# A change to a kernel

A Trainium2 kernel in raw Bass. Each change is traced through the code before it is run; then its result is given, and at the end why.

## The inputs

From the reference program:

~~~python
D_MODEL = 1024
BATCH = 1
SEQ = 1024
DEPTH = 1
DEC_BATCH = 8
DEC_SEQ = 1
PAST_LEN = 8192
PAGE_SIZE = 128
HEAD_DIM = 64
DSA_GROUPS = ((128, 1), (512, 4), (2048, 16))
DSA_HG = 4
DSA_NG = len(DSA_GROUPS)
DSA_HEADS = DSA_HG * DSA_NG
DSA_OUT = DSA_HG * HEAD_DIM
MLA_HEADS = 8
MLA_NOPE = 64
MLA_ROPE = 32
MLA_V = 64
MLA_Q_LORA = 384
MLA_KV_LORA = 256
MLA_ROW = MLA_KV_LORA + MLA_ROPE
MLA_OUT = MLA_HEADS * MLA_V
MLA_SCALE = (MLA_NOPE + MLA_ROPE) ** -0.5
ROPE_THETA = 10000.0
MEM_TOKENS = 256
MEM_HEADS = 4
MEM_HEAD_DIM = 64
MEM_WIDTH = MEM_HEADS * MEM_HEAD_DIM
D_FF = 4 * D_MODEL
REL_BUCKETS = 32
REL_MAX_DIST = 2048
EPS = 1e-6
Q_BLOCK = 128
IN_SIZES = (DSA_HEADS * HEAD_DIM,) * 3 + (MLA_Q_LORA, MLA_KV_LORA, MLA_ROPE, D_MODEL, D_MODEL)
IN_WIDTH = sum(IN_SIZES)
kernel_name = 'hybrid_dilated_mla_memory_decoder_step'
~~~

The reference program's inputs, by name, type and shape:

~~~text
x_prompt: float32 [1, 1024, 1024]
x_sample: float32 [8, 1, 1024]
mem_prompt: float32 [1, 256, 1024]
cache_dsa_w128: float32 [1, 8, 128, 2, 4, 64]
cache_dsa_w512: float32 [1, 8, 512, 2, 4, 64]
cache_dsa_w2048: float32 [1, 8, 2048, 2, 4, 64]
cache_mla: float32 [1, 640, 128, 288]
cache_mem_kv: float32 [1, 8, 256, 2, 4, 64]
page_table: int32 [8, 64]
rel_bias: float32 [32, 12]
g_mix: float32 [1, 1024]
w_in: float32 [1, 1024, 5024]
g_q: float32 [1, 384]
w_uq: float32 [1, 384, 768]
g_kv: float32 [1, 256]
w_uk: float32 [1, 256, 8, 64]
w_uv: float32 [1, 256, 8, 64]
w_pa: float32 [1, 256, 1024]
w_pb: float32 [1, 512, 1024]
w_o: float32 [1, 1024, 1024]
g_cross: float32 [1, 1024]
g_mem: float32 [1, 1024]
w_cq: float32 [1, 1024, 256]
w_ckv: float32 [1, 1024, 512]
w_co: float32 [1, 256, 1024]
g_mlp: float32 [1, 1024]
w_up: float32 [1, 1024, 4096]
w_down: float32 [1, 4096, 1024]
g_final: float32 [1024]
~~~

## The kernel

This version passes the check below. Parts that the changes do not touch are left out, as marked.

~~~python
from contextlib import ExitStack
import numpy as np
import concourse.bass as bass
from concourse import mybir
F32 = mybir.dt.float32
F32R = mybir.dt.float32r
I32 = mybir.dt.int32
ALU = mybir.AluOpType
ACT = mybir.ActivationFunctionType
AX_X = mybir.AxisListType.X
P = 128
D = 1024
# ... lines 13 to 24 left out
HD = 64
TAPS = 128
GW = HG * HD
DSA_W = NG * GW
# ... lines 29 to 32 left out
H = 8
NOPE, ROPE, VD = 64, 32, 64
# ... lines 35 to 60 left out
        self.eng, self.sem, self.n = eng, sem, 0
# ... lines 62 to 74 left out
def class_tiles():
    units = []
    for g, (w, d) in enumerate(GROUPS):
# ... lines 78 to 87 left out
def stage_dsa(nc, ins, outs, dsa, top, sem, sb, ps, mats, ones, qkvT, oaT, obT, rel_scr, rec_scr, s_out,
              n_out, ident_n):
    units = class_tiles()
    NUN = len(units)
# ... lines 92 to 97 left out
    kvt = sb(smp, "s_kv_tile", [P, NG * NB, GW])
    kv_in = [sem(f"s_kv_in{f}") for f in range(2)]
    HB = NB // 2
    def load_taps(sp, f, which):
        for g, (w, d) in enumerate(GROUPS):
# ... lines 103 to 106 left out
    with nc.Block() as block:
# ... lines 108 to 119 left out
        def _(sp):
# ... lines 121 to 123 left out
            for g, (w, _d) in enumerate(GROUPS):
                for which in range(2):
                    sp.dma_start(outs[f"s_dsa_w{w}"][0, :, w - 1, which].rearrange("b h d -> b (h d)"),
                                 skv[:, 1 + which, g * GW:(g + 1) * GW]).then_inc(s_kept, 16)
    with ExitStack() as st:
        NK = 4
        ROWS = NB * HG
        prod = sb(st, "s_prod", [P, NG, GW])
# ... lines 132 to 146 left out
        with nc.Block() as block:
# ... lines 148 to 158 left out
            def _(pe):
# ... lines 160 to 184 left out
                last.then_inc(diag_spread, 1)
                pe.wait_ge(pd_ready, 1)
                pe.wait_ge(p_copied, 1)
                for c in range(2):
                    for g in range(NG):
                        nc.tensor.matmul(ps[:, 7, c * ROWS:(c + 1) * ROWS],
                                         skv[:, 2, g * GW + c * P:g * GW + (c + 1) * P], pd[:, g, :],
                                         start=(g == 0 and c == 0), stop=False, skip_group_check=True)
                for f in range(2):
                    pe.wait_ge(kv_in[f], 16 * 2 * NG)
                for c in range(2):
                    for b in range(NB):
                        for g in range(NG):
                            last = nc.tensor.matmul(ps[:, 7, c * ROWS + b * HG:c * ROWS + (b + 1) * HG],
                                                    kvt[:, g * NB + b, c * P:(c + 1) * P],
                                                    ptk[:, g, b * HG:(b + 1) * HG], start=False,
                                                    stop=(c == 1 and b == NB - 1 and g == NG - 1),
                                                    skip_group_check=True)
                last.then_inc(s_summed, 1)
            @block.scalar
            def _(act):
                act.wait_ge(maxed, 1)
                nc.scalar.activation(sfull[:].rearrange("p g n -> p (g n)"), sfull[:].rearrange("p g n -> p (g n)"),
                                     ACT.Exp, bias=stat[:, 1:2], accum_out=stat[:, 2:3]).then_inc(s_exp, 1)
            @block.vector
            def _(dve):
                link = Link(dve, own)
                link(nc.vector.tensor_tensor(qk[:], qkvT[:, Q0:Q0 + 2 * NG, SEQ:T], qkvT[:, K0:K0 + 2 * NG, SEQ:T],
                                             ALU.mult))
                for j in range(2 * NG):
                    last = nc.vector.tensor_tensor(
                        qkm[:, j], sub(qk[:, j, 0:1], [1, NB], [0, HG]),
                        sub(hm[:, (j % 2) * HG:(j % 2) * HG + 1], [0, NB], [1, HG]), ALU.mult)
                last.then_inc(masked, 1)
                for b in range(NB):
                    dve.wait_ge(q_spread, b + 1)
                    dve.wait_ge(kv_in[b // HB], 16 * NG)
                    nc.vector.tensor_tensor(prod[:], sub(kvt[:, b, 0:1], [NB * GW, NG], [1, GW]),
                                            sub(ps[:, 2 * (b % 2), 0:1], [GW, NG], [1, GW]), ALU.mult).then_inc(q_used, 1)
                    dve.wait_ge(q_used, b + 1)
                    nc.vector.tensor_reduce(sc[:, :, b, :], prod[:].rearrange("p g (h d) -> p g h d", h=HG),
                                            AX_X, ALU.add).then_inc(k_used, 1)
                    dve.wait_ge(k_used, b + 1)
                nc.vector.tensor_copy(stat[:, 3:4], ones[0:ROWS, 0:1]).then_inc(tapped, 1)
                dve.wait_ge(s_turned, 1)
                dve.wait_ge(bias_in, 16 * NB)
                nc.vector.scalar_tensor_tensor(out=sfull[:, :, 0:TAPS], in0=ps[0:ROWS, 4, 0:3 * P].rearrange("p (g n) -> p g n", g=NG),
                                               scalar=HD ** -0.5, in1=sbias[:, :, 0:TAPS], op0=ALU.mult, op1=ALU.add)
                link(nc.vector.scalar_tensor_tensor(out=sfull[:, :, TAPS:TAPS + 1],
                                                    in0=ps[0:ROWS, 4, 384:384 + NG].rearrange("p (g n) -> p g n", n=1),
                                                    scalar=HD ** -0.5, in1=sbias[:, :, TAPS:TAPS + 1], op0=ALU.mult, op1=ALU.add))
                link(nc.vector.tensor_reduce(stat[:, 0:1], sfull[:].rearrange("p g n -> p (g n)"), AX_X, ALU.max))
                nc.vector.tensor_scalar(stat[:, 1:2], stat[:, 0:1], -1.0, None, ALU.mult).then_inc(maxed, 1)
                dve.wait_ge(s_exp, 1)
                link(nc.vector.reciprocal(stat[:, 3:4], stat[:, 2:3]))
                nc.vector.tensor_scalar(sfull[:], sfull[:], stat[:, 3:4], None, ALU.mult).then_inc(normed, 1)
                dve.wait_ge(normed, 1)
                for g in range(NG):
                    last = nc.vector.tensor_scalar(pnew[:, g, :], mats[0:ROWS, C_E:C_E + NB], sfull[:, g, TAPS:TAPS + 1], None,
                                                   ALU.mult)
                last.then_inc(diag_made, 1)
                dve.wait_ge(p_turned, 1)
                nc.vector.tensor_copy(ptk[:].rearrange("p g n -> p (g n)"), ps[:, 5, 0:NG * ROWS]).then_inc(p_copied, 1)
                dve.wait_ge(diag_spread, 1)
                nc.vector.tensor_copy(pd[:].rearrange("p g n -> p (g n)"), ps[0:NB, 6, 0:NG * ROWS]).then_inc(pd_ready, 1)
                dve.wait_ge(s_summed, 1)
                for h in range(HG):
                    part = slice(HD * (h % 2), HD * (h % 2) + HD)
                    nc.vector.tensor_copy(oaT[part, h // 2, SEQ:T],
                                          sub(ps[part, 7, (h // 2) * ROWS + h:(h // 2) * ROWS + h + 1], [HG, NB]))
    smp.close()
    vtok = sb(dsa, "vtok", [P, NUN, GW])
    tabs = ExitStack()
    tab01 = sb(tabs, "tab01", [P, 2, HG, 2 * P])
    tab2 = sb(tabs, "tab2", [P, HG, P])
    sc = sb(tabs, "dsa_sc", [P, 2, HG, 2 * P])
    pt = obT[:].rearrange("p c t -> p (c t)")[:, 0:2 * HG * 2 * P].rearrange("p (s h k n) -> p s h k n", s=2, h=HG, k=2)
    tab_in, flipped = sem("tab_in"), sem("tab_flipped")
    def rel_rows(g, start, n):
        a = rel_scr[g * HG:g * HG + 1, start:start + 1]
# ... lines 265 to 271 stand in the diff
        kunits = [u for u, (g, i, *_r) in enumerate(units) if stored(g, i)]
        def rows_of(g, i, which):
            w, d = GROUPS[g]
            buf = outs[f"p_dsa_w{w}"][0, 0][:, which].rearrange("r h d -> r (h d)")
            if g == 0:
                return buf
            if g == 1:
                return buf.rearrange("(n r) f -> r n f", r=d)[i // 2]
            return buf.rearrange("(n r) f -> r n f", r=d // 2)[i]
        with nc.Block() as block:
# ... lines 282 to 295 stand in the diff
                pe.wait_ge(tab_in, 16 * 3)
                for n in range(4):
                    nc.tensor.matmul(ps[:, 2 + n, :], flip, sc[:, n // 2, 2 * (n % 2):2 * (n % 2) + 2, :].rearrange("p h n -> p (h n)"),
                                     start=True, stop=True).then_inc(flipped, 1)
# ... lines 300 to 305 stand in the diff
                                         ps[:, 2 + 2 * g:4 + 2 * g, :].rearrange("p a n -> p (a n)"), ACT.Copy)
                act.wait_ge(flipped, 5)
# ... lines 308 to 320 stand in the diff
                    sp.dma_start(sc[:, g], rel_rows(g, 0, 2 * P)).then_inc(tab_in, 16)
                sp.dma_start(pt[:, 0, :, 0, :], rel_rows(3, P, P)).then_inc(tab_in, 16)
                for n, u in enumerate(kunits):
                    g, i = units[u][:2]
# ... lines 325 to 330 stand in the diff
    with ExitStack() as st:
        rec = sb(st, "dsa_rec", [P, 4, GW + 2 * HG])
        negm = sb(st, "dsa_negm", [P, 2, HG])
        scored, biased, own = sem("dsa_scored"), sem("dsa_biased"), sem("dsa_own")
        maxed, probs, turned = sem("dsa_maxed"), sem("dsa_probs"), sem("dsa_turned")
        pt_a, pt_v, summed, recd = sem("dsa_pt_a"), sem("dsa_pt_v"), sem("dsa_summed"), sem("dsa_recd")
        rec_out = [sem(f"rec_out{s}") for s in range(4)]
        with nc.Block() as block:
            @block.sync
            def _(sp):
                for u, (g, i, q, _prev, d) in enumerate(units):
                    sp.wait_ge(recd, u + 1)
                    if g == 0:
                        dst = rec_scr[i * P:(i + 1) * P, g, :]
                    elif g == 1:
                        dst = rec_scr[:, g, :].rearrange("(n r) f -> r n f", r=d)[i // 2, (i % 2) * P:(i % 2 + 1) * P]
                    else:
                        dst = rec_scr[:, g, :].rearrange("(n r) f -> r n f", r=d // 2)[i]
                    sp.dma_start(dst, rec[:, u % 4, :]).then_inc(rec_out[u % 4], 16)
                for s in range(4):
                    sp.wait_ge(rec_out[s], 16 * NUN // 4)
            @block.tensor
            def _(pe):
                def score(u):
                    g, i, (base, dims), prev, d = units[u]
                    if u >= 2:
                        pe.wait_ge(biased, u - 1)
                    kb, kd = (base - P * d, [[d, 2 * P]]) if prev else (base, dims)
                    n = 2 * P if prev else P
                    for h in range(HG):
                        part = slice(HD * (h % 2), HD * (h % 2) + HD)
                        last = nc.tensor.matmul(
                            ps[:, 2 * (u % 2) + h % 2, (h // 2) * 256:(h // 2) * 256 + n],
                            pick(Q0 + 2 * g + h // 2, part, base, dims),
                            pick(K0 + 2 * g + h // 2, part, kb, kd), start=True, stop=True)
                    last.then_inc(scored, 1)
                def turn(u):
                    prev = units[u][3]
                    pe.wait_ge(probs, u + 1)
                    if u >= 1:
                        pe.wait_ge(pt_a, u)
                        pe.wait_ge(pt_v, u)
                    for h in range(HG):
                        for kt in range(2 if prev else 1):
                            last = nc.tensor.transpose(ps[:, 4 + h // 2, (h % 2) * 256 + kt * P:(h % 2) * 256 + (kt + 1) * P],
                                                       sc[:, u % 2, h, kt * P:(kt + 1) * P], ident)
                    last.then_inc(turned, 1)
                def apply(u):
                    prev = units[u][3]
                    pe.wait_ge(pt_a, u + 1)
                    pe.wait_ge(pt_v, u + 1)
                    if u >= 2:
                        pe.wait_ge(recd, u - 1)
                    for h in range(HG):
                        nk = 2 if prev else 1
                        for kt in range(nk):
                            v = vtok[:, u - (nk - 1) + kt, h * HD:(h + 1) * HD]
                            last = nc.tensor.matmul(ps[:, 6 + u % 2, h * HD:(h + 1) * HD], pt[:, u % 2, h, kt, :], v,
                                                    start=(kt == 0), stop=(kt == nk - 1))
                    last.then_inc(summed, 1)
                score(0)
                for u in range(NUN + 1):
                    if u + 1 < NUN:
                        score(u + 1)
                    if u < NUN:
                        turn(u)
                    if u >= 1:
                        apply(u - 1)
            @block.scalar
            def _(act):
                def exps(u):
                    n = 2 * P if units[u][3] else P
                    act.wait_ge(maxed, u + 1)
                    for h in range(HG):
                        last = nc.scalar.activation(sc[:, u % 2, h, 0:n], sc[:, u % 2, h, 0:n], ACT.Exp,
                                                    bias=negm[:, u % 2, h:h + 1],
                                                    accum_out=rec[:, u % 4, GW + HG + h:GW + HG + h + 1])
                    last.then_inc(probs, 1)
                exps(0)
                for u in range(NUN):
                    if u + 1 < NUN:
                        exps(u + 1)
                    act.wait_ge(turned, u + 1)
# ... lines 414 to 416 left out
                    nc.scalar.activation(pt[:, u % 2, 2:4, 0:k, :],
                                         ps[:, 5, :].rearrange("p (h k n) -> p h k n", h=2, k=2)[:, :, 0:k, :],
                                         ACT.Copy).then_inc(pt_a, 1)
            @block.vector
            def _(dve):
                link = Link(dve, own)
                def front(u):
# ... lines 424 to 427 left out
                    if u >= 2:
                        dve.wait_ge(turned, u - 1)
# ... lines 430 to 438 left out
                    link(nc.vector.tensor_reduce(rec[:, u % 4, GW:GW + HG], sc[:, u % 2, :, 0:n], AX_X, ALU.max))
                    nc.vector.tensor_scalar(negm[:, u % 2, :], rec[:, u % 4, GW:GW + HG], -1.0, None,
                                            ALU.mult).then_inc(maxed, 1)
                front(0)
                for u in range(NUN + 1):
                    if u + 1 < NUN:
                        front(u + 1)
                    if u < NUN:
                        k = 2 if units[u][3] else 1
                        dve.wait_ge(turned, u + 1)
# ... lines 449 to 453 left out
                    if u >= 1:
                        dve.wait_ge(summed, u)
                        nc.vector.tensor_copy(rec[:, (u - 1) % 4, 0:GW], ps[:, 6 + (u - 1) % 2, 0:GW]).then_inc(recd, 1)
    tabs.close()
    with ExitStack() as st:
        RW = GW + 2 * HG
# ... lines 460 to 467 left out
        merged, turned = sem("mrg_merged"), sem("mrg_turned")
        with nc.Block() as block:
# ... lines 470 to 479 left out
            def _(dve):
# ... lines 481 to 483 left out
                def weights(f):
                    dve.wait_ge(rec_in[f], 16 * HT)
                    r = rt[:, f * HT:(f + 1) * HT]
                    link(nc.vector.tensor_reduce(mx[:, f], by_head(r[:, :, :, GW:GW + HG]), AX_X, ALU.max))
                    nc.vector.tensor_tensor(wt[:, f], r[:, :, :, GW:GW + HG],
                                            sub(mx[:, f, 0, 0:1], [HG, HT], [0, NG], [1, HG]), ALU.subtract).then_inc(shifted, 1)
                    dve.wait_ge(weighed, f + 1)
                    link(nc.vector.tensor_tensor(wl[:, f], wt[:, f], r[:, :, :, GW + HG:RW], ALU.mult))
# ... lines 492 to 495 left out
                def out_copy(t):
                    dve.wait_ge(turned, t + 1)
                    nc.vector.tensor_copy(oaT[:, :, t * P:(t + 1) * P],
                                          ps[:, t % 2, 0:GW].rearrange("p (c n) -> p c n", c=2))
                for t in range(QT):
# ... lines 501 to 505 left out
                    link(nc.vector.tensor_tensor(r[:, 0, 0:GW], r[:, 0, 0:GW], r[:, 1, 0:GW], ALU.add))
                    nc.vector.tensor_tensor(r[:, 0, 0:GW], r[:, 0, 0:GW], r[:, 2, 0:GW], ALU.add).then_inc(merged, 1)
# ... lines 508 to 511 left out
            def _(pe):
                for t in range(QT):
# ... lines 514 to 516 left out
                    last.then_inc(turned, 1)
def stage_mla(nc, ins, outs, top, sem, sb, ps, mats, ones, gq, gkv, latT, lat, obT, part_scr, s_copy, end_phase,
# ... lines 519 to 532 left out
    vtok = sb(mla, "mla_vtok", [P, QT, H * VD])
    wuk = sb(mla, "wuk", [P, 2, H // 2, 2 * NOPE])
    with ExitStack() as st:
# ... lines 536 to 557 left out
        projected, copied = sem("uq_projected"), sem("uq_copied")
# ... lines 559 to 563 left out
        with nc.Block() as block, nc.allow_non_contiguous_dma(reason="weights as they lie"):
# ... lines 565 to 578 left out
            def _(pe):
# ... lines 580 to 585 left out
                for c in range(H // 2 + 2):
                    if c >= 2:
                        pe.wait_ge(copied, c - 1)
# ... lines 589 to 593 left out
                pe.wait_ge(copied, H // 2 + 2)
# ... lines 595 to 627 left out
            def _(act):
                for c in range(H // 2 + 2):
                    act.wait_ge(projected, c + 1)
                    dst = qnT[:, c] if c < H // 2 else qraw[:, c - H // 2]
                    nc.scalar.activation(dst.rearrange("p (a t) -> p a t", a=NT), ps[:, 3 * (c % 2):3 * (c % 2) + 3, 0:TC],
                                         ACT.Copy).then_inc(copied, 1)
                for t in range(QT):
                    act.wait_ge(v_made, t + 1)
                    nc.scalar.activation(vtok[:, t, :], ps[:, 4 + t % 2, :], ACT.Copy).then_inc(v_copied, 1)
# ... lines 637 to 640 left out
            def _(dve):
# ... lines 642 to 645 left out
                dve.wait_ge(copied, H // 2 + 2)
# ... lines 647 to 671 left out
    with ExitStack() as st:
# ... lines 673 to 679 left out
        k_made, k_copied = sem("k_made"), sem("k_copied")
# ... lines 681 to 683 left out
        turned = [sem("mla_turned_lo"), sem("mla_turned_hi")]
# ... lines 685 to 689 left out
        def his(u):
            return sum(1 for _h, t in tiles[:u] if t >= 4)
        with nc.Block() as block:
            @block.sync
            def _(sp):
                sp.dma_start(table[:], ins["page_table"].rearrange("b n -> (b n)")[None, :]).then_inc(tab_in, 16)
                sp.wait_ge(tab_in, 16)
                for g, (w, _d) in enumerate(GROUPS):
# ... lines 698 to 702 left out
            def _(pe):
                def keys(h, half):
                    if 2 * h + half > 0:
                        pe.wait_ge(k_copied, 2 * h + half)
# ... lines 707 to 711 left out
                def score(u):
                    h, t = tiles[u]
                    if t == 0:
# ... lines 715 to 718 left out
                        pe.wait_ge(k_copied, 2 * h + 2)
# ... lines 720 to 728 left out
                def turn(u):
                    t = tiles[u][1]
                    pe.wait_ge(probs, u + 1)
                    for hi in range(t // 4 + 1):
                        done = his(u) if hi else u
                        if done:
                            pe.wait_ge(pt_copied[hi], done)
# ... lines 736 to 738 left out
                        last.then_inc(turned[hi], 1)
                def apply(u):
# ... lines 741 to 746 left out
                    for k in range(t + 1):
                        last = nc.tensor.matmul(ps[:, 6, 0:VD], pt[:, u % 2, k, :], vtok[:, k, h * VD:(h + 1) * VD],
# ... lines 749 to 753 left out
                for u, (h, t) in enumerate(tiles):
# ... lines 755 to 770 left out
            def _(act):
                def key_copy(h, half):
                    act.wait_ge(k_made, 2 * h + half + 1)
                    nc.scalar.activation(kh[0:NOPE, h % 2, half * 512:(half + 1) * 512], ps[0:NOPE, 7, :],
                                         ACT.Copy).then_inc(k_copied, 1)
                def exp(u):
                    n = (tiles[u][1] + 1) * P
                    act.wait_ge(maxed, u + 1)
                    if u >= 2:
                        act.wait_ge(turned[0], u - 1)
                        if his(u - 1):
                            act.wait_ge(turned[1], his(u - 1))
# ... lines 783 to 787 left out
                nc.scalar.activation(qh[0:NOPE, 0, :], qnT[0:NOPE, 0, 0:SEQ], ACT.Copy).then_inc(q0_set, 1)
                nc.scalar.activation(qh[NOPE:HR, 0, :], qrT[0:ROPE, 0, 0:SEQ], ACT.Copy).then_inc(q0_set, 1)
# ... lines 790 to 792 left out
                for u, (h, t) in enumerate(tiles):
                    if u + 1 < N_U:
                        exp(u + 1)
                    if t >= 4:
                        act.wait_ge(turned[1], his(u + 1))
                        if u >= 2:
                            act.wait_ge(applied, u - 1)
                        nc.scalar.activation(pt[:, u % 2, 4:t + 1, :].rearrange("p k n -> p (k n)"),
                                             ps[:, 5, 0:(t - 3) * P], ACT.Copy).then_inc(pt_copied[1], 1)
                    if t in (1, 3) and h + 1 < H:
                        key_copy(h + 1, t // 2)
                for t in range(1, QT, 2):
                    act.wait_ge(o_turned, t + 1)
                    nc.scalar.activation(obT[:, :, t * P:(t + 1) * P], ps[:, t % 4, :].rearrange("p (c n) -> p c n", c=4),
                                         ACT.Copy).then_inc(ob_copied[1], 1)
            @block.vector
            def _(dve):
# ... lines 810 to 831 left out
                for u, (h, t) in enumerate(tiles):
# ... lines 833 to 836 left out
                    dve.wait_ge(turned[0], u + 1)
# ... lines 838 to 870 left out
    with ExitStack() as st:
# ... lines 872 to 909 left out
        with nc.Block() as block:
# ... lines 911 to 1002 left out
            def _(act):
                def front(b, v, u):
# ... lines 1005 to 1010 left out
                    nc.scalar.activation(rc[:, s], rows[:, v, :, KL:ROW], ACT.Copy).then_inc(r_packed, 1)
                    if v == 0:
# ... lines 1013 to 1015 left out
                        nc.scalar.activation(q_now[:], src[0], ACT.Copy).then_inc(q_set, 1)
                        nc.scalar.activation(qr_now[:], src[1], ACT.Copy).then_inc(q_set, 1)
                    for g in (1, 3):
                        act.wait_ge(t_made[1], u * 2 + (g // 2 + 1))
                        nc.scalar.activation(rt[:, :, g * 512:(g + 1) * 512], ps[:, 2:4, :], ACT.Copy
# ... lines 1021 to 1064 left out
    with ExitStack() as st:
# ... lines 1066 to 1079 left out
        shifted, weighed, done, turned = sem("mm_shifted"), sem("mm_weighed"), sem("mm_done"), sem("mm_turned")
        copied, unlat = sem("mm_copied"), sem("mm_unlat")
        with nc.Block() as block:
# ... lines 1083 to 1093 left out
            def _(pe):
# ... lines 1095 to 1098 left out
                pe.wait_ge(done, 1)
                for c in range(2):
                    last = nc.tensor.transpose(ps[:, 1, c * BH:(c + 1) * BH], accm[:, c * P:(c + 1) * P], ident_n(BH))
                last.then_inc(turned, 1)
                pe.wait_ge(copied, 1)
# ... lines 1104 to 1113 left out
            def _(dve):
# ... lines 1115 to 1137 left out
                nc.vector.tensor_scalar(accm[:], accm[:], stat[:, 3:4], None, ALU.mult).then_inc(done, 1)
                dve.wait_ge(turned, 1)
                nc.vector.tensor_copy(olS[:].rearrange("p c n -> p (c n)"), ps[:, 1, 0:2 * BH]).then_inc(copied, 1)
# ... lines 1141 to 1146 left out
def stage_rest(nc, ins, outs, top, sem, sb, ps, mats, ones, eps, gains, oaT, obT, x_scr, xnl_scr, rstd_scr, s_out, n_out, ident_n,
# ... lines 1148 to 1202 left out
    with ExitStack() as mg:
# ... lines 1204 to 1208 left out
        with ExitStack() as st:
# ... lines 1210 to 1224 left out
            with nc.Block() as block:
                @block.sync
                def _(sp):
                    def step(i):
                        for j, (off, w, kc) in enumerate(((OFF_GA, w_pa, 2), (OFF_GB, w_pb, 4))):
# ... lines 1230 to 1278 left out
                def _(act):
                    def upper(i, j):
# ... lines 1281 to 1285 left out
                        nc.scalar.activation(wh[:, j], raw[:, j], ACT.Copy).then_inc(hi_made[j], 1)
# ... lines 1287 to 1328 left out
        with ExitStack() as st:
# ... lines 1330 to 1337 left out
            with nc.Block() as block:
# ... lines 1339 to 1357 left out
                def _(act):
# ... lines 1359 to 1363 left out
                    for k in range(2):
                        nc.scalar.activation(xnh[:, k], mT[:, k], ACT.Copy).then_inc(m_hi, 1)
                    for c in range(KD):
# ... lines 1367 to 1370 left out
                        nc.scalar.activation(wh[:, s], raw[:, s], ACT.Copy).then_inc(hi_made[s], 1)
                        if c == 0:
                            for k in range(2, KD):
                                nc.scalar.activation(xnh[:, k], mT[:, k], ACT.Copy).then_inc(m_hi, 1)
# ... lines 1375 to 1412 left out
    with ExitStack() as ca:
        xnT = sb(ca, "cross_xn", [P, KD, T])
        rstd = oaT[:, 1]
        W2 = 2 * GW
# ... lines 1417 to 1420 left out
        with ExitStack() as st:
# ... lines 1422 to 1425 left out
            wcq = sb(st, "w_cq_sb", [P, KD, GW])
            stat = sb(st, "mem_stat", [P, 3, MT])
            mem_in, w_in, wcq_in, own = sem("mem_in"), sem("cross_w_in"), sem("wcq_in"), sem("mem_own")
            squared, scaled, turned, copied = sem("mem_squared"), sem("mem_scaled"), sem("mem_turned"), sem("mem_copied")
            q_made, q_copied, kv_made, kv_copied = sem("cq_made"), sem("cq_copied"), sem("ckv_made"), sem("ckv_copied")
# ... lines 1431 to 1433 left out
            with nc.Block() as block:
                @block.sync
                def _(sp):
# ... lines 1437 to 1439 left out
                    sp.wait_ge(kv_copied, MT)
# ... lines 1441 to 1443 left out
                def _(act):
# ... lines 1445 to 1448 left out
                    for k in range(KD):
                        nc.scalar.activation(xnT[:, k], hT[:, k], ACT.Copy, scale=gains[:, 1, k:k + 1]).then_inc(x_scaled, 1)
# ... lines 1451 to 1457 left out
                def _(dve):
# ... lines 1459 to 1470 left out
                    for n in range(KD // 2):
                        dve.wait_ge(turned, n + 1)
# ... lines 1473 to 1475 left out
                        last.then_inc(copied, 1)
                    for t in range(MT):
                        dve.wait_ge(kv_made, t + 1)
                        nc.vector.tensor_copy(mkv[:, t], ps[:, 6 + t, :]).then_inc(kv_copied, 1)
# ... lines 1480 to 1482 left out
                def _(pe):
# ... lines 1484 to 1499 left out
                    for n in range(KD // 2):
                        if n >= 2:
                            pe.wait_ge(copied, n - 1)
# ... lines 1503 to 1506 left out
                        last.then_inc(turned, 1)
                    pe.wait_ge(copied, KD // 2)
# ... lines 1509 to 1514 left out
                    pe.wait_ge(kv_copied, MT)
# ... lines 1516 to 1522 left out
        with ExitStack() as st:
# ... lines 1524 to 1527 left out
            normed, turned, pt_a, pt_v = sem("ca_normed"), sem("ca_turned"), sem("ca_pt_a"), sem("ca_pt_v")
            summed, o_copied = sem("ca_summed"), sem("ca_o_copied")
            with nc.Block() as block:
# ... lines 1531 to 1535 left out
                def _(pe):
# ... lines 1537 to 1545 left out
                    def turn(u):
# ... lines 1547 to 1554 left out
                        last.then_inc(turned, 1)
                    def apply(u):
# ... lines 1557 to 1560 left out
                        for h in range(HG):
                            for k in range(MT):
                                last = nc.tensor.matmul(ps[0:HD, 6 + u % 2, h * P:(h + 1) * P],
                                                        mkv[:, k, GW + h * HD:GW + (h + 1) * HD], pt[:, u % 2, h, k, :],
# ... lines 1565 to 1575 left out
                def _(act):
                    def exps(u):
                        act.wait_ge(maxed, u + 1)
                        if u >= 2:
                            act.wait_ge(turned, u - 1)
# ... lines 1581 to 1587 left out
                    for u in range(QT):
                        if u + 1 < QT:
                            exps(u + 1)
                        act.wait_ge(turned, u + 1)
                        if u >= 2:
                            act.wait_ge(summed, u - 1)
                        nc.scalar.activation(pt[:, u % 2, 2:4].rearrange("p h k n -> p (h k n)"), ps[:, 5, :], ACT.Copy).then_inc(pt_a, 1)
                @block.vector
                def _(dve):
# ... lines 1597 to 1610 left out
                    for u in range(QT + 1):
                        if u + 1 < QT:
                            front(u + 1)
                        if u < QT:
                            dve.wait_ge(turned, u + 1)
# ... lines 1616 to 1627 left out
        with ExitStack() as st:
            ROWS = NB * HG
            qtok = sb(st, "cs_qtok", [NB, GW])
            prod = sb(st, "cs_prod", [P, 2, GW])
# ... lines 1632 to 1636 left out
            own, scored, turned, maxed = sem("cs_own"), sem("cs_scored"), sem("cs_turned"), sem("cs_maxed")
            probs, normed, p_turned, p_copied, summed = (sem("cs_probs"), sem("cs_normed"), sem("cs_p_turned"),
                                                         sem("cs_p_copied"), sem("cs_summed"))
            with nc.Block() as block:
                @block.tensor
                def _(pe):
# ... lines 1643 to 1646 left out
                    for b in range(NB):
                        if b >= 2:
                            pe.wait_ge(q_used, b - 1)
                        nc.tensor.matmul(ps[:, b % 2, 0:GW], sub(mats[0:NB, C_ID + b:C_ID + b + 1], [0, P]), qtok[:],
# ... lines 1651 to 1654 left out
                    last.then_inc(turned, 1)
# ... lines 1656 to 1660 left out
                    for c in range(2):
                        for b in range(NB):
                            for t in range(MT):
                                last = nc.tensor.matmul(ps[:, 5, c * ROWS + b * HG:c * ROWS + (b + 1) * HG],
                                                        kvt[:, b, t, GW + c * P:GW + (c + 1) * P],
# ... lines 1666 to 1673 left out
                def _(dve):
                    link = Link(dve, own)
                    dve.wait_ge(q_turned, 1)
                    nc.vector.tensor_copy(qtok[:], ps[0:NB, 4, 0:GW]).then_inc(q_tok, 1)
                    for b in range(NB):
                        dve.wait_ge(q_spread, b + 1)
                        dve.wait_ge(kv_in[b], 16)
                        for t in range(MT):
                            last = nc.vector.tensor_tensor(prod[:, t, :], kvt[:, b, t, 0:GW], ps[:, b % 2, 0:GW], ALU.mult)
# ... lines 1683 to 1686 left out
                    dve.wait_ge(turned, 1)
# ... lines 1688 to 1702 left out
    with ExitStack() as st:
# ... lines 1704 to 1720 left out
        with nc.Block() as block:
# ... lines 1722 to 1757 left out
            def _(act):
                def upper_x(lo, hi):
                    for k in range(lo, hi):
                        nc.scalar.activation(xnh[:, k], hT[:, k], ACT.Copy, scale=gains[:, 2, k:k + 1]).then_inc(x_upper, 1)
# ... lines 1762 to 1768 left out
                def step(i, last=False):
                    for j in range(2 * KD):
# ... lines 1771 to 1773 left out
                        nc.scalar.activation(wh[:, s], raw[:, s], ACT.Copy).then_inc(hi_made[s], 1)
# ... lines 1775 to 1778 left out
                        if 1 <= j <= KD:
                            at_least(act, squared, i * KD + j)
                            nc.scalar.activation(uh[:, j - 1], sq[:, 1 - s], ACT.Copy).then_inc(u_hi, 1)
# ... lines 1782 to 1857 left out
    with ExitStack() as st:
# ... lines 1859 to 1862 left out
        turned, copied = sem("y_turned"), sem("y_copied")
        y_out = [sem("y_out0"), sem("y_out1")]
        with nc.Block() as block:
            @block.tensor
            def _(pe):
# ... lines 1868 to 1872 left out
                for t in range(QT + 1):
                    n = P if t < QT else NB
                    if t >= 2:
                        pe.wait_ge(copied, t - 1)
# ... lines 1877 to 1879 left out
                    last.then_inc(turned, 1)
# ... lines 1881 to 1887 left out
            def _(dve):
# ... lines 1889 to 1893 left out
                for t in range(QT + 1):
                    n = P if t < QT else NB
                    dve.wait_ge(turned, t + 1)
                    if t >= 2:
                        dve.wait_ge(y_out[t % 2], 16 * (t // 2))
                    nc.vector.scalar_tensor_tensor(
                        out=y[0:n, t % 2, :].rearrange("p (a n) -> p a n", a=2),
                        in0=ps[0:n, 2 * (t % 2):2 * (t % 2) + 2, :], scalar=stat[0:n, 1, t:t + 1],
                        in1=gb[0:n].rearrange("p (a n) -> p a n", a=2), op0=ALU.mult, op1=ALU.mult).then_inc(copied, 1)
            @block.sync
            def _(sp):
                g = ins["g_final"][0:1]
                sp.dma_start(gb[:], bass.AP(tensor=g.tensor, offset=g.offset, ap=[[0, P], [1, D]])).then_inc(g_in, 16)
                for t in range(QT + 1):
                    n = P if t < QT else NB
                    sp.wait_ge(copied, t + 1)
# ... lines 1910 to 1913 left out
def build(nc, ins, outs):
    top = ExitStack()
    with top:
        phase_sems = []
        def sem(name):
            phase_sems.append(nc.alloc_semaphore(name=name))
            return phase_sems[-1]
# ... lines 1921 to 1928 left out
        ps = top.enter_context(nc.psum_tensor("ps", [P, 8, 512], F32))
# ... lines 1930 to 1941 left out
        rec_scr = dram("rec_scr", [SEQ, NG, GW + 2 * HG])
# ... lines 1943 to 2012 left out
        with ExitStack() as st:
# ... lines 2014 to 2024 left out
            with nc.Block() as block, nc.allow_non_contiguous_dma(reason="gains are short columns"):
# ... lines 2026 to 2036 left out
                def _(act):
# ... lines 2038 to 2040 left out
                    for n, name in enumerate(("g_mix", "g_cross", "g_mlp", "g_final", "g_mem")):
# ... lines 2042 to 2046 left out
                    for t in range(QT + 1):
# ... lines 2048 to 2051 left out
                        if t == 4:
                            act.wait_ge(rel_copied, NTAB)
                            for r, (g, _step) in enumerate(TABLES):
# ... lines 2055 to 2108 left out
        with inp:
# ... lines 2110 to 2124 left out
            with nc.Block() as block, nc.allow_non_contiguous_dma(reason="narrow rope columns"):
# ... lines 2126 to 2165 left out
                def _(act):
                    def upper(s, i, extra=0):
                        act.wait_ge(landed[s], i * 16 + 16 + extra)
                        at_least(act, used[s], i)
                        nc.scalar.activation(wh[:, s], raw[:, s], ACT.Copy).then_inc(hi_made[s], 1)
                    def upper_x(lo, hi):
                        for k in range(lo, hi):
                            nc.scalar.activation(xnh[:, k], hT[:, k], ACT.Copy, scale=gains[:, 0, k:k + 1]).then_inc(x_hi, 1)
# ... lines 2174 to 2243 left out
def constants():
# ... lines 2245 to 2258 left out
    for g, (group, d) in enumerate(TABLES):
# ... lines 2260 to 2293 left out
~~~

## The check

Each version is built for the chip and then run in the instruction-level simulator with its race detector on. The run must end, and the outputs must be finite and agree with the reference within bounds. A version can fail by a data race, a semaphore race, a deadlock, NaN or inf, wrong values, a read of memory that it has not written, or a refusal by the build. The simulator fills memory that was never written with NaN and refuses most reads of bytes that still belong to an earlier tile. The race detector takes semaphore waits and drains, with what follows from them, as order. Queue order serves between TensorE's matmuls and transposes, except in the row-tile case below; on another engine it does not order a compute instruction's write after an earlier compute instruction's read, whatever the distance. It also counts as data races, when nothing orders them, two engines on one PSUM bank and 32-partition quadrant, reads included; two matmuls from different row tiles of one tiling mode into one bank and quadrant; and two Pool instructions in which different Q7 cores both read or both write the same 16 partitions, the cores being counted from each operand's start partition. A wait on an engine's compute instruction covers its earlier compute instructions. Most reads of SBUF or PSUM bytes last written under another tensor's name are refused, padding included.

## Change 1, to the kernel above

~~~diff
--- before.py
+++ after.py
@@ -265,7 +265,8 @@
         return bass.AP(tensor=a.tensor, offset=a.offset, ap=[[1, P], [VROW, HG], [1, n]])
     with ExitStack() as st:
         kst = sb(st, "kst", [P, 2, GW])
-        turned, copied = sem("kv_turned"), sem("kv_copied")
+        turned, copied, k_copied = sem("kv_turned"), sem("kv_copied"), sem("k_copied_out")
+        bank = (0, 1, 7)
         k_stored = [sem("k_stored0"), sem("k_stored1")]
         def stored(g, i):
             return (g == 0 and i == QT - 1) or (g == 1 and i % 2 == 1) or g == 2
@@ -282,14 +283,17 @@
             @block.tensor
             def _(pe):
                 for u, (g, i, q, _prev, _d) in enumerate(units):
-                    if u >= 2:
-                        pe.wait_ge(copied, u - 1)
+                    if u >= 3:
+                        pe.wait_ge(copied, u - 2)
+                        done = sum(1 for k in kunits if k <= u - 3)
+                        if done:
+                            pe.wait_ge(k_copied, done)
                     for c in range(2):
-                        last = nc.tensor.transpose(ps[:, u % 2, 256 + c * P:256 + (c + 1) * P],
+                        last = nc.tensor.transpose(ps[:, bank[u % 3], 256 + c * P:256 + (c + 1) * P],
                                                    pick(V0 + 2 * g + c, slice(0, P), *q), ident)
                     if u in kunits:
                         for c in range(2):
-                            last = nc.tensor.transpose(ps[:, u % 2, c * P:(c + 1) * P],
+                            last = nc.tensor.transpose(ps[:, bank[u % 3], c * P:(c + 1) * P],
                                                        pick(K0 + 2 * g + c, slice(0, P), *q), ident)
                     last.then_inc(turned, 1)
                 flip = mats[:, C_FLIP:C_FLIP + P]
@@ -300,6 +304,9 @@
                 nc.tensor.matmul(ps[:, 6, :], flip, pt[:, 0, :, 0, :], start=True, stop=True).then_inc(flipped, 1)
             @block.scalar
             def _(act):
+                for u in range(NUN):
+                    act.wait_ge(turned, u + 1)
+                    nc.scalar.activation(vtok[:, u, :], ps[:, bank[u % 3], 256:512], ACT.Copy).then_inc(copied, 1)
                 for g in range(2):
                     act.wait_ge(flipped, 2 * g + 2)
                     nc.scalar.activation(tab01[:, g].rearrange("p h n -> p (h n)"),
@@ -308,13 +315,11 @@
                 nc.scalar.activation(tab2[:].rearrange("p h n -> p (h n)"), ps[:, 6, :], ACT.Copy)
             @block.vector
             def _(dve):
-                for u in range(NUN):
+                for n, u in enumerate(kunits):
                     dve.wait_ge(turned, u + 1)
-                    if u in kunits:
-                        n = kunits.index(u)
+                    if n >= 2:
                         dve.wait_ge(k_stored[n % 2], n // 2 * 16)
-                        nc.vector.tensor_copy(kst[:, n % 2, :], ps[:, u % 2, 0:GW])
-                    nc.vector.tensor_copy(vtok[:, u, :], ps[:, u % 2, 256:512]).then_inc(copied, 1)
+                    nc.vector.tensor_copy(kst[:, n % 2, :], ps[:, bank[u % 3], 0:GW]).then_inc(k_copied, 1)
             @block.sync
             def _(sp):
                 for g in range(2):
@@ -325,6 +330,7 @@
                     sp.wait_ge(copied, u + 1)
                     sp.dma_start(rows_of(g, i, 1), vtok[:, u, :]).then_inc(s_out, 16)
                     n_out[0] += 1
+                    sp.wait_ge(k_copied, n + 1)
                     sp.dma_start(rows_of(g, i, 0), kst[:, n % 2, :]).then_inc(k_stored[n % 2], 16)
                 for s in range(2):
                     sp.wait_ge(k_stored[s], 16 * ((len(kunits) + 1 - s) // 2))
~~~

### Trace

1. The diff in order.
 - Hunk 1 adds the semaphore `k_copied` ("k_copied_out") and `bank = (0, 1, 7)`.
 - Hunk 2 changes the tensor queue. The transposes rotate over banks 0, 1 and 7 by `bank[u % 3]`, and the guard begins at `u >= 3` with waits on `copied` and `k_copied`.
 - Hunk 3 gives the scalar queue the copy `vtok[:, u, :] <- ps[:, bank[u % 3], 256:512]` for every unit, incrementing `copied`, ahead of the table copies.
 - Hunk 4 leaves the vector queue only `kst[:, n % 2, :] <- ps[:, bank[u % 3], 0:GW]` for the kunits, incrementing `k_copied`; the `k_stored` wait now applies only for `n >= 2`.
 - Hunk 5 adds `sp.wait_ge(k_copied, n + 1)` before the K store.

2. Unit numbers. `class_tiles` is left out, but printed lines fix most of it. `stored(g, i)` is true for g=0 at i=QT-1, for g=1 at odd i, and for every g=2 unit. SEQ is 1024 and P is 128, so QT is 8. Group 1 has d=4 with `[i // 2]` over 4 residues, so 8 units. Group 2 uses `r=d // 2` = 8, so 8 units. Taken in group order that makes NUN 24 and kunits 7, 9, 11, 13, 15, 16 to 23, thirteen in all. The exact numbers do not matter below; what matters is that kunits is not empty, and group 2 alone ensures that.

3. Are the PE writes into a reused bank guarded? For u=0, 1, 2 the banks are 0, 1, 7, each written for the first time. At u=3 (bank 0) PE waits `copied >= 1`, so the unit 0 V copy is complete; `done` counts kunits <= 0, which is 0. At u=10 (bank 1) the wait is `copied >= 8`, which covers unit 7, and `done` = 1, so `k_copied >= 1` covers the K copy of unit 7. At u=23 (bank 7, since 23 % 3 = 2) the waits are `copied >= 21` and the kunits <= 20 (7, 9, 11, 13, 15, 16 to 20, that is 10), so unit 20, the last user of that bank, has been read by both. PE writes against both readers are ordered.

4. Do the banks meet the flip matmuls? `ps[:, 2 + n, :]` for n 0 to 3 is banks 2 to 5, and the last one is bank 6. The rotation uses 0, 1 and 7, so it stays disjoint. The ACT table copies read banks 2 to 6, while DVE reads only 0, 1 and 7 here. Bank 7 was last read in the preceding decoder block by the `oaT` copies, and that block has closed. Nothing is met there.

5. Do the two readers of one unit meet in time? Take the first kunit, u=7, bank[7 % 3] = bank[1] = 1. PE performs two V transposes into columns 256 to 511 and two K transposes into columns 0 to 255 of bank 1, then `last.then_inc(turned, 1)` makes `turned` 8.
 ACT executes `act.wait_ge(turned, u + 1)` with 8 and reads `ps[:, 1, 256:512]` over all 128 partitions.
 DVE executes `dve.wait_ge(turned, u + 1)` with 8 and reads `ps[:, 1, 0:GW]`, also over all 128 partitions. Here n=0, so no `k_stored` wait applies.
 Both are released by the same increment. The columns differ, but the bank and all four quadrants are the same. The Trainium skill's PSUM page states that ScalarE and VectorE accesses to one bank and quadrant collide, read against read included and disjoint columns included.

6. Does some other wait order that pair? ACT's loop waits only on `turned`, never on `k_copied`. DVE's loop waits on `turned` and, from n=2, on `k_stored[n % 2]`; it never waits on `copied`.
 The indirect route is the store. At n=2 (u=11) DVE waits `k_stored[0] >= 16`, the store of n=0, which SP issues after `copied >= 8` and `k_copied >= 1`. That orders DVE's unit 11 copy after ACT's unit 7 copy, not after ACT's unit 11 copy.
 In the other direction, PE's `k_copied` wait at u=10 holds later units' transposes, so ACT's copy of unit 10 follows DVE's of unit 7, while ACT's own unit 7 read precedes it freely. No path links the two reads of one unit. The removed code had both copies on the vector queue, so one engine owned both reads; moving V away opens the pair.

7. Do reads of different units collide too? DVE at unit 7 uses bank 1, and ACT could move on to units 8 and 9 in banks 7 and 0. Unit 10 in bank 1 is held by PE's wait. Only the same-unit pair is unordered, but it recurs at each kunit, for instance u=16 (bank 1) and u=17 (bank 7).

8. Is there a deadlock? PE at u needs ACT's and DVE's copies of units <= u-3, which need only `turned` and older stores. SP issues the table loads without waits, then for n=0 waits `copied >= 8` and `k_copied >= 1`, both of which depend on PE having passed unit 7. DVE at n=12 waits `k_stored[0] >= 96`, meaning six stores on slot 0 (n = 0, 2, 4, 6, 8, 10), all issued earlier by SP. ACT reaches `flipped` only after all V copies, and the flip matmuls wait for nothing from ACT beyond V copies. No cycle forms.

9. Are the semaphores and the `kst` slots sound? `copied` is incremented only by ACT and `k_copied` only by DVE, each in one queue. `k_stored[s]` has one store in flight per slot: store n is issued after `k_copied >= n + 1`, and copy n waited for store n-2. Skipping the n < 2 wait drops only a wait for value 0. SP now waits for the K copy itself, since `copied` no longer covers it. The final waits, 7 and 6 stores times 16, match thirteen kunits.

10. Are the new operands legal? ACT reads PSUM and writes SBUF in `vtok`, 256 columns on both sides, and the read stays inside one bank. `vtok` is filled for all units before the next block's matmuls read it. One more semaphore is allocated; the total cannot be formed from the printed lines.

11. Weighing. Values would be right under ordered execution, there is no cycle, and slot reuse is guarded. The one fault is the ACT read and the DVE read of the same bank in all quadrants, both released by `turned` alone, starting at the first kunit. No edge exists on any schedule, so the race detector should report a PSUM bank conflict between the scalar copy to `vtok` and the vector copy to `kst`. The forecast is a data race.

Verdict before the run: it fails with a data race (chance of passing: 3 in 100).

### Result

The version failed with a data race.

~~~text
PsumBankConflict: PSUM bank conflict (core 0): Activation READ(ps) and the earlier DVE READ(ps) both use PSUM bank 1, partitions 0-31, and nothing orders them: the earlier instruction is DVE instruction #117 and engine Activation is only synchronized with DVE instructions through #116.
Prior Instruction I-1700 : DVE TensorCopy wait:S[kv_turned]>=8 out=[dt.float32@kst_set:[[512, 128], [1, 256]]] in=[dt.float32@ps_set+512:[[4096, 128], [1, 256]]]  update:S[k_copied_out]++1
Current Instruction I-1658 : ACT Activation wait:S[kv_turned]>=8 out=[dt.float32@vtok_set+1792:[[6144, 128], [1, 256]]] in=[dt.float32@ps_set+768:[[4096, 128], [1, 256]], 0, 1, 0] func=ActivationFunctionType.Copy  update:S[kv_copied]++1
~~~

## Trying a fix

Steps 5 and 6 found this fault: at u=7 the ACT copy to `vtok` and the DVE copy to `kst` read bank 1 after `kv_turned` >= 8 alone. The DVE copy has to wait for `copied`; making ACT wait would tie V to the K stores.

~~~diff
--- before.py
+++ after.py
@@ -318,4 +318,5 @@
                 for n, u in enumerate(kunits):
                     dve.wait_ge(turned, u + 1)
+                    dve.wait_ge(copied, u + 1)
                     if n >= 2:
                         dve.wait_ge(k_stored[n % 2], n // 2 * 16)
~~~

Each K read now follows the V read of its unit, and PE already waits for both before it reuses a bank. The new risk is a cycle, but ACT waits only on `turned`, and the PE wait at u needs copies of units up to u-3, so none closes. The K stores keep their own wait on `k_copied`. A second fault in the left-out lines is possible but unlikely, so a pass is expected. Chance of passing: 94 in 100.

The patched version passed the check.

The pass confirms that one wait on `copied` removes the conflict without a deadlock; it was not run on a chip. The patch cures the fault, keeps the three banks and both copy queues, and gives up overlap of one unit's two copies. "ACT waits only on `turned`" holds for its V loop alone: `act.wait_ge(flipped, 2 * g + 2)` follows. "Has to wait" is too strong: separate banks for K and V could also serve.

## Why change 1 failed

The rule comes from the race detector and the Trainium skill's PSUM page: two engines may not use one PSUM bank and 32-partition quadrant unordered, reads included, even at disjoint columns. Before the change both copies stood on the vector queue, so one engine made both reads.

A chip would be harmed where the reads overlap: the PSUM page measured ScalarE-read against VectorE-read raising `PSUM_COLLISION`, with mostly wrong data. Overlap is possible, since one increment releases both, but this was not run.

The trace in hindsight. The forecast was right. Step 5 decided it, naming the unit, the bank and the count of `turned` that the message gives; step 6 then looked for an indirect order and correctly found none.

The recounts hold: 1 + 4 + 8 = 13 kunits; ten of them up to unit 20; `12 // 2 * 16` = 96; final waits for seven and six stores.

Step 2 inferred the unit order from `stored` and `rows_of` because `class_tiles` is left out. The message's wait for 8 and offset 1792 confirm unit 7 as a kunit. Step 10's semaphore total stayed open, and the run got past the build. Step 8's freedom from deadlock was not settled by the first result; the patched version, which has one wait more and removes none, ran to its end and bears it out.

To carry over. When a PSUM access moves to another engine's queue, check whether the engines now share a bank and quadrant, and whether a wait orders each access against the other engine's, reads included; disjoint columns do not separate them, and guarding the TensorE writer against both readers does not order the readers with each other.
